# A change to a kernel

A Trainium2 kernel in raw Bass. Each change is traced through the code before it is run; then its result is given, and at the end why.

## The inputs

From the reference program:

~~~python
D_MODEL = 1024
BATCH = 1
SEQ = 256
DEPTH = 2
D_FF = 2816
DN_HEADS = 4
DN_HEAD_DIM = 128
DN_KEY_DIM = DN_HEADS * DN_HEAD_DIM
DN_VAL_DIM = DN_HEADS * DN_HEAD_DIM
DN_CONV = 4
DN_CHUNK = 64
CV_CHANNELS = 512
CV_KERNEL = 31
MLA_HEADS = 4
MLA_Q_LORA = 384
MLA_KV_LORA = 256
MLA_NOPE = 128
MLA_ROPE = 64
MLA_V = 128
ATTN_BLOCK = 128
ROPE_THETA = 10000.0
N_BRANCHES = 3
DEEPNORM_ALPHA = (2 * DEPTH) ** 0.25
DEEPNORM_BETA = (8 * DEPTH) ** -0.25
NORM_EPS = 1e-5
IN_SIZES = (DN_KEY_DIM, DN_KEY_DIM, DN_VAL_DIM, DN_VAL_DIM, DN_HEADS, DN_HEADS,
            2 * CV_CHANNELS, MLA_Q_LORA, MLA_KV_LORA, MLA_ROPE, N_BRANCHES * D_MODEL)
D_IN = sum(IN_SIZES)
N_MIXERS = 2
CONV_WIDTH = 3
ATTN_GROUPS = ((128, 1), (512, 4), (2048, 16))
N_GROUPS = len(ATTN_GROUPS)
HEADS_PER_GROUP = 5
HEAD_DIM = 64
ATTN_WIDTH = N_GROUPS * HEADS_PER_GROUP * HEAD_DIM
N_EXPERTS = 8
TOP_K = 2
D_FF_EXPERT = 2816
RMS_EPS = 1e-6
N_EVEN = (DEPTH + 1) // 2
N_ODD = DEPTH // 2
def setup_inputs(seed=0):
    out = dict(first_inputs(seed))
    for name, value in second_inputs(seed + 1).items():
        if name != "x":
            out[name + "_2"] = value
    return out
def setup_inputs(seed=0):
    import zlib
    import numpy as np
    out = dict(_drawn_inputs(seed))
    spreads = {}
    factors = {'b_gate': 8.0,
     'dn_a_log': 2.888,
     'dn_norm_w': 18.223,
     'cv_glu_b': 7.794,
     'cv_dw_b': 6.033,
     'cv_ln_g': 8.0,
     'cv_ln_b': 8.0,
     'cv_b_pw2': 4.579,
     'mla_q_norm_w': 8.0,
     'mla_kv_norm_w': 8.0}
    for name, (base, spread) in spreads.items():
        noise = np.random.default_rng([zlib.crc32(name.encode()), seed]).standard_normal(out[name].shape)
        drawn = base * np.exp(spread * noise) if base else spread * noise
        out[name] = jnp.asarray(drawn.astype(out[name].dtype))
    for name, factor in factors.items():
        out[name] = (out[name] * factor).astype(out[name].dtype)
    return out
~~~

## The kernel

This version passes the check below. Parts that the changes do not touch are left out, as marked.

~~~python
from contextlib import ExitStack
import numpy as np
import concourse.bass as bass
from concourse import mybir
F32 = mybir.dt.float32
F32R = mybir.dt.float32r
I32 = mybir.dt.int32
ALU = mybir.AluOpType
ACT = mybir.ActivationFunctionType
AX = mybir.AxisListType
P = 128
SEQ, D, DEPTH = 256, 1024, 2
TT = SEQ // P
KD = D // P
FF, FSTEP = 2816, 256
NS = FF // FSTEP
FB = FSTEP // P
# ... lines 18 to 22 left out
QB, KVB = QL // P, KVL // P
ALPHA = (2 * DEPTH) ** 0.25
LN_EPS, RMS_EPS, L2_EPS = 1e-5, 1e-6, 1e-6
# ... lines 26 to 31 left out
AH, AD, AG, AJ = 15, 64, 3, 5
AW = AH * AD
# ... lines 34 to 41 left out
LN_LAYER = 3
ROW_GATE, ROW_CONV, ROW_GLU, ROW_DWB, ROW_LNG, ROW_LNB, ROW_PW, ROW_QN, ROW_KVN, ROWS = (
# ... lines 44 to 71 left out
E_WIDTH, E_STEPS = 512, 6
# ... lines 73 to 98 left out
def build(nc, a, out):
    with ExitStack() as ctx:
        def sb(name, shape, dt=F32):
            return ctx.enter_context(nc.sbuf_tensor(name, shape, dt))
        def sem(name):
            return ctx.enter_context(nc.semaphore(name))
        def v3(tile, at, *dims):
            n = int(np.prod(dims))
            piece = tile[:, at:at + n]
            if len(dims) == 1:
                return piece
            names = "abcd"[:len(dims)]
            return piece.rearrange(f"p ({' '.join(names)}) -> p {' '.join(names)}", **dict(zip(names, dims)))
# ... lines 112 to 119 left out
        H = sb("H", [P, TT, D])
        HT = sb("HT", [P, KD, SEQ])
        ffn_tmp = sb("ffn_tmp", [P, 2 * FB * SEQ])
        row_g = sb("row_g", [P, D])
        row_b = sb("row_b", [P, D])
# ... lines 125 to 145 left out
        moments = sb("moments", [P, TT, 2])
        spread = sb("spread", [P, TT, 2])
        small = sb("small", [P, 328])
        arena_at = nc.sbuf_base
        arena = sb("arena", [P, 21552])
# ... lines 151 to 154 left out
        banks = ctx.enter_context(nc.psum_tensor("banks", [P, 8, 512], F32))
        acc = banks[:, 0:4, :].rearrange("p (t n) c -> p t (n c)", t=TT)
# ... lines 157 to 160 left out
        gate_parts, up_parts, down_parts = parts(6144, 2048, KD, FSTEP), parts(10240, 2048, KD, FSTEP), parts(14336, 2048, FB, D)
        x_parts, unit_parts = parts(2048, 2048, KD, SEQ), parts(0, 512, FB, SEQ)
        last_down_parts, last_unit_parts = parts(6144, 2048, FB, D), parts(10240, 512, FB, SEQ)
# ... lines 164 to 227 left out
        x_norm = v3(arena, 0, TT, D)
# ... lines 229 to 231 left out
        conv_o = v3(arena, 8224, KD, SEQ)
# ... lines 233 to 240 left out
        a_oT = v3(arena, 9728, KD, SEQ)
# ... lines 242 to 257 left out
        gate_row = row_g
# ... lines 259 to 282 left out
        gate_done, up_done, down_done = sem("gate_done"), sem("up_done"), sem("down_done")
        gate_high, up_high, down_high = sem("gate_high"), sem("up_high"), sem("down_high")
        gate_low, up_low, down_low = sem("gate_low"), sem("up_low"), sem("down_low")
        x_high, x_low = sem("x_high"), sem("x_low")
        unit_ready, unit_high = sem("unit_ready"), sem("unit_high")
        silu_done, act_ready, mod_used = sem("silu_done"), sem("act_ready"), sem("mod_used")
        mod_summed, mod_col_done = sem("mod_summed"), sem("mod_col_done")
        panel_in = [sem("panel0_in"), sem("panel1_in")]
        panel_used = sem("panel_used")
        norm_in, param_in = sem("norm_in"), sem("param_in")
        var_ready, std_ready, norm_done = sem("var_ready"), sem("std_ready"), sem("norm_done")
        turned, ht_ready = sem("turned"), sem("ht_ready")
# ... lines 295 to 313 left out
        y_done, y_merged = sem("y_done"), sem("y_merged")
        lora_var, lora_std, lora_norm, lora_turned, lora_ready = (
            sem("lora_var"), sem("lora_std"), sem("lora_norm"), sem("lora_turned"), sem("lora_ready"))
        up_pair, up_taken, qv_done, v_taken, q_rotated = sem("up_pair"), sem("up_taken"), sem("qv_done"), sem("v_taken"), sem("q_rotated")
# ... lines 318 to 324 stand in the diff
        a_pT_done, a_pT_ready, a_o_done, a_o_ready = sem("a_pT_done"), sem("a_pT_ready"), sem("a_o_done"), sem("a_o_ready")
        a_oT_done, a_oT_ready = sem("a_oT_done"), sem("a_oT_ready")
# ... lines 327 to 334 left out
        def expert_done(i, name, before=False):
# ... lines 336 to 338 left out
        def _(sp):
# ... lines 340 to 343 left out
            def gate_load(gate, n, s):
                sp.wait_ge(gate_low, n + s + 1)
                sp.dma_start(gate_w[:], gate[:, :, columns(s % NS if isinstance(s, int) else s)]).then_inc(gate_in, 16)
            def up_load(up, n, s):
                sp.wait_ge(up_low, n + s + 1)
                sp.dma_start(up_w[:], up[:, :, columns(s % NS if isinstance(s, int) else s)]).then_inc(up_in, 16)
            def down_load(down, n, s):
                sp.wait_ge(down_low, n + s + 1)
# ... lines 352 to 380 left out
            def panel_load(pieces, use, parity, l=None):
                sp.wait_ge(panel_used, use + 1)
                at = 0
                for name, r0, nr, c0, cols in pieces:
                    k = -(-nr // P)
                    src = a[name][bass.ds(l, 1), r0:r0 + nr, c0:c0 + cols] if l is not None else a[name][0:1, r0:r0 + nr, c0:c0 + cols]
                    if nr % P:
                        dst = panel[parity][0:nr, at:at + cols]
                        src = src.rearrange("o p n -> p (o n)")
                    else:
                        dst = v3(panel[parity], at, k, cols)
                        src = src.rearrange("o (k p) n -> p (o k) n", p=P)
                    sp.dma_start(dst, src).then_inc(panel_in[parity], 16)
                    at += k * cols
            def norm_loads(which, l):
                sp.dma_start(row_g[:], row(a[which + "_g"][bass.ds(l, 1), :])).then_inc(norm_in, 16)
                sp.dma_start(row_b[:], row(a[which + "_b"][bass.ds(l, 1), :])).then_inc(norm_in, 16)
# ... lines 398 to 423 left out
            with sp.Fori(0, DEPTH) as l:
                n = l * FFN_LAYER
                mod = a["mod_w_2"][bass.ds(l, 1)]
# ... lines 427 to 447 left out
            def expert_fetch(i, name, sources):
# ... lines 449 to 452 left out
                src = source[:, c.start // P:c.stop // P, :] if name[0] == "d" else source[:, :, c]
                sp.dma_start(expert_tile(name), src).then_inc(expert_in[E_SLOT[name]], 16)
            first = expert(0)
# ... lines 456 to 469 left out
            for t in range(TT):
                sp.wait_ge(out_ready, t + 1)
                sp.dma_start(out[0, t * P:(t + 1) * P, :], H[:, t, :]).then_inc(stored, 16)
# ... lines 473 to 530 left out
        mm = nc.tensor.matmul
# ... lines 532 to 534 left out
        def split_mm(out, w, x, start, stop):
            mm(out, w[0], x[0], start=start, stop=False)
            mm(out, w[0], x[1], start=False, stop=False)
            return mm(out, w[1], x[0], start=False, stop=stop)
        def ffn_in(bank, weights):
            for f in range(FB):
                for k in range(KD):
                    last = split_mm(banks[:, bank, f * SEQ:(f + 1) * SEQ], [w[:, k, f * P:(f + 1) * P] for w in weights],
                                    [v[:, k, :] for v in x_parts], k == 0, k == KD - 1)
            return last
        def ffn_gate(pe, n, s, ffn_in=ffn_in):
            pe.wait_ge(gate_low, n + s + 2)
            pe.wait_ge(silu_done, n + s + 1)
            ffn_in(4, gate_parts).then_inc(gate_done, 1)
        def ffn_up(pe, n, s, ffn_in=ffn_in):
# ... lines 550 to 564 stand in the diff
            ffn_gate(pe, n, 0)
            ffn_up(pe, n, 0)
# ... lines 567 to 577 stand in the diff
                for t in range(TT):
                    last = mm(banks[:, 6 + b // 4, (b % 4) * P:(b % 4 + 1) * P], x_norm[:, t, b * P:(b + 1) * P], pick[:, t, :],
                              start=t == 0, stop=t == TT - 1)
            last.then_inc(gathered, 1)
        def expert_in_pe(pe, i, name, bank, before=False):
# ... lines 583 to 594 left out
        def expert_turn_pe(pe, s, step):
# ... lines 596 to 598 left out
            last.then_inc(turned, 1)
        def expert_down_pe(pe, i, s, step):
            pe.wait_ge(expert_lo, E_BASE + expert_done(i, f"d{s}"))
            pe.wait_ge(act_ready, step + 1)
            w = expert_parts(f"d{s}")
            blocks = expert_cols(s) // P
            for c in range(2):
# ... lines 606 to 608 left out
                if s == E_STEPS - 1 and c == 0:
                    last.then_inc(down_done, 1)
            last.then_inc(expert_used, 1)
        def expert_pe(pe, i, final=False):
# ... lines 613 to 649 left out
        def turn_h(pe, done):
            for t in range(TT):
                pe.wait_ge(norm_done, done + t + 1)
                for half in range(2):
# ... lines 654 to 656 left out
                    last.then_inc(turned, 1)
        act_fn = nc.scalar.activation
        def panel_high(act, n, s, landed_, done, tile, weights, high):
            act.wait_ge(landed_, (n + s) * 16 + 16)
            act.wait_ge(done, n + s + 1)
            for half in halves(tile):
                act_fn(weights[0][:, half, :], tile[:, half, :], ACT.Copy).then_inc(high, 1)
        def halves(tile):
            k = tile.shape[1] // 2
            return slice(0, k), slice(k, 2 * k)
# ... lines 667 to 675 left out
        def turned_act(act, before):
            for t in range(TT):
                act.wait_ge(turned, before + 2 * t + 2)
                act_fn(x_parts[0][:, :, t * P:(t + 1) * P], turned_tile(t), ACT.Copy).then_inc(x_high, 1)
        def x_high_act(act, x=x_parts, width=SEQ):
            act.drain()
            for half in halves(HT):
                act_fn(x[0][:, half, :], HT[:, half, 0:width], ACT.Copy).then_inc(x_high, 1)
        def silu_act(act, n, s, width):
            act.wait_ge(gate_done, n + s + 2)
            act.wait_ge(unit_ready, n + s + 1)
            act_fn(ffn_tmp[:, 0:width], banks[:, 4, 0:width], ACT.Silu).then_inc(silu_done, 1)
        def ffn_act(act, n):
            def step(s, final=False):
# ... lines 690 to 697 left out
                act_fn((last_unit_parts if final else unit_parts)[0], act_t, ACT.Copy).then_inc(unit_high, 1)
# ... lines 699 to 702 left out
        def expert_high_act(act, i, name):
# ... lines 704 to 707 left out
            tile, high = expert_tile(name), expert_high(name)
            for half in halves(tile):
                act_fn(high[:, half, :], tile[:, half, :], ACT.Copy).then_inc(expert_hi, 1)
        def expert_silu_act(act, i, s, step, width):
            act.wait_ge(expert_used, E_BASE + expert_done(i, f"g{s}"))
            act.wait_ge(unit_ready, step + 1)
            act_fn(ffn_tmp[:, 0:width], banks[:, 4, 0:width], ACT.Silu).then_inc(silu_done, 1)
        def expert_unit_act(act, s, step):
            blocks = expert_cols(s) // P
            act.wait_ge(turned, E_TURNED + step + 1 - E_AT)
            act_fn(slot_unit_parts[0][:, 0:blocks, :], banks[:, 3, 0:blocks * P].rearrange("p (f c) -> p f c", f=blocks),
                   ACT.Copy).then_inc(unit_high, 1)
        def expert_act(act, i, weigh_act, gathered_act, slots_act, last=False):
# ... lines 721 to 730 left out
            final = E_STEPS - 1
# ... lines 732 to 737 left out
            expert_unit_act(act, final, at + final)
            if not last:
                expert_high_act(act, i, "u0")
            slots_act(i)
            if not last:
# ... lines 743 to 750 stand in the diff
                act.wait_ge(turned, before + i + 1)
                act_fn(HT[:, 4 * half:4 * half + 4, t * P:(t + 1) * P],
                       banks[:, (6, 4)[t] + half, :].rearrange("p (b c) -> p b c", b=4), ACT.Copy).then_inc(ht_ready, 1)
        tt, ts, stt = nc.vector.tensor_tensor, nc.vector.tensor_scalar, nc.vector.scalar_tensor_tensor
# ... lines 755 to 765 left out
        def panel_low(dve, n, s, high, tile, weights, low):
            for i, half in enumerate(halves(tile)):
                dve.wait_ge(high, (n + s) * 2 + i + 1)
# ... lines 769 to 776 left out
        def x_low_vec(dve, f, x=x_parts, width=SEQ):
            for i, half in enumerate(halves(HT)):
                dve.wait_ge(x_high, f * 2 + i + 1)
                tt(x[1][:, half, :], HT[:, half, 0:width], x[0][:, half, :].bitcast(F32), ALU.subtract).then_inc(x_low, 1)
        def turned_vec(dve, f):
            for t in range(TT):
                c = slice(t * P, (t + 1) * P)
                dve.wait_ge(x_high, f * 2 + t + 1)
                tt(x_parts[1][:, :, c], turned_tile(t), x_parts[0][:, :, c].bitcast(F32), ALU.subtract).then_inc(x_low, 1)
        def unit_vec(dve, n, s, width):
            dve.wait_ge(silu_done, n + s + 2)
            dve.wait_ge(up_done, n + s + 2)
            tt(v3(ffn_tmp, FB * SEQ, width), ffn_tmp[:, 0:width], banks[:, 5, 0:width], ALU.mult).then_inc(unit_ready, 1)
        def ffn_vec(dve, n, m=None):
            def step(s, final=False):
                if not final:
                    gate_vec(dve, n, s + 1)
                if m is not None and not final:
                    mod_vec(dve, m, s + 1, bass.ds(s * MOD_COLS + MOD_COLS, MOD_COLS))
                elif m is not None:
# ... lines 797 to 806 stand in the diff
                dve.wait_ge(unit_high, n + s + 1)
                tt(units[1], act_t, units[0].bitcast(F32), ALU.subtract).then_inc(act_ready, 1)
            up_vec(dve, n, 0)
            if m is not None:
                mod_vec(dve, m, 0, slice(0, MOD_COLS))
            with dve.Fori(0, NS - 1) as s:
                step(s)
            step(NS - 1, True)
        def expert_low_vec(dve, i, name):
            tile, rest, high = expert_tile(name), expert_tile(name, True), expert_high(name)
# ... lines 817 to 820 left out
        def expert_unit_vec(dve, i, s, step, width):
            dve.wait_ge(silu_done, step + 2)
            dve.wait_ge(expert_used, E_BASE + expert_done(i, f"u{s}"))
            tt(ffn_tmp[:, E_WIDTH:E_WIDTH + width], ffn_tmp[:, 0:width], banks[:, 5, 0:width], ALU.mult).then_inc(unit_ready, 1)
        def expert_rest_vec(dve, s, step):
            blocks = expert_cols(s) // P
            dve.wait_ge(unit_high, step + 1)
            tt(slot_unit_parts[1][:, 0:blocks, :], banks[:, 3, 0:blocks * P].rearrange("p (f c) -> p f c", f=blocks),
               slot_unit_parts[0][:, 0:blocks, :].bitcast(F32), ALU.subtract).then_inc(act_ready, 1)
        def expert_vec(dve, i, last=False):
# ... lines 831 to 839 left out
            final = E_STEPS - 1
            expert_rest_vec(dve, final - 1, at + final - 1)
            expert_low_vec(dve, i, f"d{final}")
            expert_unit_vec(dve, i, final, at + final, expert_cols(final))
# ... lines 844 to 846 left out
            expert_rest_vec(dve, final, at + final)
            if not last:
# ... lines 849 to 876 stand in the diff
                return panel[use % 2]
# ... lines 878 to 881 left out
            def project(tile, c, bank, half):
                for k in range(KD):
                    last = mm(bank[:, half * SEQ:(half + 1) * SEQ], tile[:, k, c:c + P], HT[:, k, :], start=k == 0, stop=k == KD - 1)
                return last
            def projection(use, first_pair):
                tile = v3(panel_ready(use), 0, KD, PANEL)
                for j in range(2):
# ... lines 889 to 892 left out
                    if j == 1:
                        pe.drain().then_inc(panel_used, 1)
# ... lines 895 to 914 left out
            pe.drain().then_inc(panel_used, 1)
# ... lines 916 to 919 left out
            pe.drain().then_inc(panel_used, 1)
# ... lines 921 to 926 left out
            pe.drain().then_inc(panel_used, 1)
# ... lines 928 to 1031 left out
            for c in range(4):
# ... lines 1033 to 1042 left out
                src = v_new if c else u_tok
# ... lines 1044 to 1057 left out
            pe.drain().then_inc(panel_used, 1)
# ... lines 1059 to 1067 left out
            pe.drain().then_inc(panel_used, 1)
# ... lines 1069 to 1090 left out
            for j in range(4):
                pe.wait_ge(y_merged, l * 12 + 4 + j + 1)
                src, w, kb = (cqT, uq_h, QB) if j < 2 else (ckvT, ukv_h, KVB)
# ... lines 1094 to 1099 left out
            pe.drain().then_inc(panel_used, 1)
# ... lines 1101 to 1120 left out
            for h in range(HEADS):
                for i in range(3):
                    src = first_s[:, h, :] if i == 0 else second_s[:, h, (i - 1) * P:i * P]
# ... lines 1124 to 1132 left out
            tile = v3(panel_ready(17), 0, HEADS, D)
            pe.wait_ge(mo_ready, l + 1)
            for j in range(4):
                out_pairs(tile, moT, HEADS, j, 2, mo_ready, l + 1)
# ... lines 1137 to 1151 stand in the diff
            def flat(ap):
                return ap.rearrange("p a b -> p (a b)")
            def gate_pair(i):
                act.wait_ge(pair_done, l * 22 + i)
                for half in range(2):
                    b = 2 * (i - 11) + half
                    last = act_fn(gates[:, b, :], banks[:, 4 + i % 4, half * SEQ:(half + 1) * SEQ], ACT.Sigmoid,
                                  bias=pcol[:, ROW_GATE + b:ROW_GATE + b + 1])
# ... lines 1160 to 1167 left out
            for i in range(6, 10):
                act.wait_ge(pair_done, l * 22 + i + 1)
                for half in range(2):
                    b = 2 * (i - 6) + half
                    dst = glu_a[:, b, :] if b < CB else glu_s[:, b - CB, :]
                    last = act_fn(dst, banks[:, 4 + i % 4, half * SEQ:(half + 1) * SEQ], ACT.Identity if b < CB else ACT.Sigmoid,
                                  bias=pcol[:, ROW_GLU + b:ROW_GLU + b + 1])
# ... lines 1175 to 1198 left out
            act_fn(soft_n, soft_n, ACT.Ln, bias=1.0).then_inc(gate_log, 1)
            act.wait_ge(tok_var, l + 1)
            act_fn(tok_sum, tok_sum, ACT.Sqrt, bias=L2_EPS).then_inc(tok_std, 1)
# ... lines 1202 to 1253 left out
            for b in range(CB):
                last = act_fn(cvT[:, b, :], banks[:, 6 + b // 2, (b % 2) * SEQ:(b % 2 + 1) * SEQ], ACT.Silu,
                              scale=pcol[:, ROW_LNG + b:ROW_LNG + b + 1], bias=pcol[:, ROW_LNB + b:ROW_LNB + b + 1])
# ... lines 1257 to 1299 left out
        def mixer_vec(dve, l):
# ... lines 1301 to 1320 left out
            for j in range(TAPS):
                dve.drain()
                for b in range(CB):
                    w = dwcol[:, CB * j + b:CB * j + b + 1]
                    src = glu_pad[:, b, 2 + j:2 + j + SEQ]
# ... lines 1326 to 1436 left out
            for c in range(4):
# ... lines 1438 to 1457 left out
                last.then_inc(y_merged, 1)
# ... lines 1459 to 1471 left out
            def merge(j, first_y, first_gate):
# ... lines 1473 to 1476 left out
                tt(m, m, branch, ALU.add).then_inc(y_merged, 1)
# ... lines 1478 to 1501 left out
            for j in range(2):
                src = banks[:, 4 + 3 * j, 0:SEQ].rearrange("p (h c) -> p h c", h=2)
                tt(first_s[:, j::2, :], src, mask, ALU.add)
                src = banks[:, 5 + j, :].rearrange("p (h c) -> p h c", h=2)
# ... lines 1506 to 1513 left out
            nc.vector.reciprocal(s_sum, s_sum)
            dve.drain()
            tt(first_s, first_s, wide(s_sum[:, 0:4], HEADS, P), ALU.mult)
# ... lines 1517 to 1523 stand in the diff
        PAIRS, TAKEN = DEPTH * 22, DEPTH * 23
        @block.tensor
        def _(pe):
            for s in (gate_done, up_done, down_done):
                pe.drain().then_inc(s, 1)
            pe.drain().then_inc(panel_used, 2)
# ... lines 1530 to 1537 left out
            with pe.Fori(0, DEPTH) as l:
# ... lines 1539 to 1543 left out
                mixer_pe(pe, l)
                turn_h(pe, l * 6 + 4)
# ... lines 1546 to 1558 stand in the diff
                last.then_inc(grow_done, 1)
                pe.wait_ge(ht_ready, 4 * (DEPTH + 1 + j))
                pe.wait_ge(grow_ready, j + 1)
            def panel_ready(use):
                pe.wait_ge(panel_in[use % 2], landed_second(use))
                return panel[use % 2]
            norm_pe(0)
            for use in range(6):
                tile = v3(panel_ready(use), 0, KD, PANEL)
                for j in range(2):
# ... lines 1569 to 1571 left out
                    for half in range(2):
                        c = (2 * j + half) * P
                        for k in range(KD):
                            last = mm(banks[:, 4 + i % 4, half * SEQ:(half + 1) * SEQ], tile[:, k, c:c + P], HT[:, k, :],
                                      start=k == 0, stop=k == KD - 1)
                    last.then_inc(pair_done, 1)
                pe.drain().then_inc(panel_used, 1)
# ... lines 1579 to 1591 stand in the diff
            for i in range(12):
                use, t = 8 + i // 2, i % 2
                cols = min(PANEL, 2 * AW - PANEL * (i // 2)) if i < 8 else AW // 2
                tile = v3(panel_ready(use), 0, KD, cols)
                if i >= 4:
                    pe.wait_ge(pair_taken, TAKEN + 8 + i - 3)
                for k in range(KD):
                    last = mm(banks[:, 4 + i % 4, 0:cols], HT[:, k, t * P:(t + 1) * P], tile[:, k, :], start=k == 0, stop=k == KD - 1)
                last.then_inc(pair_done, 1)
                if t == 1:
                    pe.drain().then_inc(panel_used, 1)
# ... lines 1603 to 1638 left out
            for q in range(4):
                for half in range(2):
                    b = 2 * q + half
                    n = min(P, AW - b * P)
                    for t in range(TT):
# ... lines 1644 to 1659 stand in the diff
                    last = mm(banks[:, 6, t * NE:(t + 1) * NE], HT[:, k, t * P:(t + 1) * P], router[:, k, :], start=k == 0, stop=k == KD - 1)
            last.then_inc(route_done, 1)
# ... lines 1662 to 1679 left out
        def _(act):
# ... lines 1681 to 1685 left out
            act_fn(small[:, 320:324], banks[:, 0, 160:164], ACT.Copy).then_inc(col_ready, 1)
# ... lines 1687 to 1689 left out
            with act.Fori(0, DEPTH) as l:
# ... lines 1691 to 1694 left out
                std_act(act, l * LN_LAYER + 1, 4 * LN_EPS)
                ht_act(act, l * 12 + 4)
                mixer_act(act, l)
                std_act(act, l * LN_LAYER + 2, LN_EPS)
                gate_act(act, n + NS, 0)
                turned_act(act, l * 12 + 8)
# ... lines 1701 to 1712 stand in the diff
                    for half in range(2):
                        b = 2 * q + half
# ... lines 1715 to 1720 stand in the diff
                last.then_inc(grow_ready, 1)
            norm_act(0)
            for i in range(8):
# ... lines 1724 to 1732 stand in the diff
                act.wait_ge(pair_done, PAIRS + 12 + i + 1)
                use, t = i // 2, i % 2
                cols = min(PANEL, 2 * AW - PANEL * use) if i < 8 else AW // 2
                dst = a_qk[:, t, use * PANEL:use * PANEL + cols] if i < 8 else a_v[:, t, (use - 4) * cols:(use - 3) * cols]
                act_fn(dst, banks[:, 4 + i % 4, 0:cols], ACT.Copy).then_inc(pair_taken, 1)
# ... lines 1738 to 1753 left out
            for q in range(4):
                act.wait_ge(a_oT_done, q + 1)
                blocks_act(a_oT, 4 + q, q).then_inc(a_oT_ready, 1)
# ... lines 1757 to 1759 left out
            def gathered_act(i):
                act.wait_ge(gathered, i + 1)
                for b in range(KD):
                    last = act_fn(HT[:, b, 0:P], banks[:, 6 + b // 4, (b % 4) * P:(b % 4 + 1) * P], ACT.Identity,
                                  scale=mod_scale[:, b:b + 1], bias=mod_col[:, 72 + b:73 + b])
                last.then_inc(x_ready, 1)
                x_high_act(act, slot_x_parts, P)
            def slots_act(i):
                act.wait_ge(down_done, i + FFNS * NS + 2)
                act_fn(slot_out[:, 0:512], banks[:, 0, :], ACT.Copy)
                act.wait_ge(expert_used, E_BASE + expert_done(i, "d5"))
                act_fn(slot_out[:, 512:D], banks[:, 1, :], ACT.Copy).then_inc(slots_taken, 1)
            def weigh_act(i):
                act.wait_ge(weigh_turned, i + 1)
                act_fn(weighT.rearrange("p t c -> p (t c)"), banks[:, 2, 0:SEQ], ACT.Copy).then_inc(weigh_taken, 1)
# ... lines 1775 to 1786 left out
        def _(dve):
# ... lines 1788 to 1790 left out
            dve.drain().then_inc(norm_done, TT)
# ... lines 1792 to 1827 left out
            with dve.Fori(0, DEPTH) as l:
                n = l * FFN_LAYER
# ... lines 1830 to 1864 stand in the diff
            for i in range(4):
                two = slice(2 * i, 2 * i + 2)
                dve.wait_ge(pair_done, PAIRS + 8 + i + 1)
                tt(v_pad[:, two, 4:260], banks[:, 4 + i, :].rearrange("p (a b) -> p a b", a=2), c_conv[:, two, :], ALU.mult)
                for j in range(3):
                    dve.drain()
                    for b in (2 * i, 2 * i + 1):
                        w = misc_col[:, 8 + 8 * j + b:9 + 8 * j + b]
                        if j == 0:
                            ts(conv_o[:, b, :], v_pad[:, b, 2:2 + SEQ], w, None, ALU.mult)
                        else:
                            stt(conv_o[:, b, :], v_pad[:, b, 2 + j:2 + j + SEQ], w, conv_o[:, b, :], ALU.mult, ALU.add)
# ... lines 1877 to 1890 stand in the diff
                src = a_qk[:, t, :].rearrange("p (h c) -> p h c", c=AD)
# ... lines 1892 to 1895 left out
                x1, x2 = src[:, :, 0:HALF], src[:, :, HALF:]
# ... lines 1897 to 1937 left out
            for t in range(TT):
                for i, heads in enumerate((8, AH - 8)):
                    c = slice(8 * i * AD, (8 * i + heads) * AD)
# ... lines 1941 to 1948 stand in the diff
            nc.vector.memset(experts_sum, 0.0)
# ... lines 1950 to 1953 left out
            def first_largest(src, top, hot):
                nc.vector.tensor_reduce(top, src, AX.X, ALU.max)
# ... lines 1956 to 2052 left out
            with dve.Fori(0, last_item) as i:
# ... lines 2054 to 2057 left out
                dve.drain()
            expert_vec(dve, last_item, True)
# ... lines 2060 to 2071 stand in the diff
        'cv_w_pw2', 'cv_b_pw2', 'mla_q_norm_w', 'mla_w_uq', 'mla_kv_norm_w', 'mla_w_ukv', 'mla_w_o', 'w_out', 'ln2_g',
        'ln2_b', 'ffn2_w_gate', 'ffn2_w_up', 'ffn2_w_down', 'ln3_g', 'ln3_b', 'c_2', 'positions_2', 'mod_w_2',
# ... lines 2074 to 2090 left out
~~~

## The check

Each version is built for the chip and then run in the instruction-level simulator with its race detector on. The run must end, and the outputs must be finite and agree with the reference within bounds. A version can fail by a data race, a semaphore race, a deadlock, NaN or inf, wrong values, a read of memory that it has not written, or a refusal by the build. The simulator fills memory that was never written with NaN and refuses most reads of bytes that still belong to an earlier tile. The race detector takes semaphore waits and drains, with what follows from them, as order. Queue order serves between TensorE's matmuls and transposes, except in the row-tile case below; on another engine it does not order a compute instruction's write after an earlier compute instruction's read, whatever the distance. It also counts as data races, when nothing orders them, two engines on one PSUM bank and 32-partition quadrant, reads included; two matmuls from different row tiles of one tiling mode into one bank and quadrant; and two Pool instructions in which different Q7 cores both read or both write the same 16 partitions, the cores being counted from each operand's start partition. A wait on an engine's compute instruction covers its earlier compute instructions. Most reads of SBUF or PSUM bytes last written under another tensor's name are refused, padding included.

## Change 1, to the kernel above

~~~diff
--- before.py
+++ after.py
@@ -318,7 +318,7 @@
         rot_turned, rot_ready = sem("rot_turned"), sem("rot_ready")
         score_done, max_ready, exp_ready, prob_ready = sem("score_done"), sem("max_ready"), sem("exp_ready"), sem("prob_ready")
         probT_done, probT_ready, mo_done, mo_ready = sem("probT_done"), sem("probT_ready"), sem("mo_done"), sem("mo_ready")
-        mix_done = sem("mix_done")
+        mix_done, tile_done = sem("mix_done"), sem("tile_done")
         diag_ready, grow_done, grow_ready, conv_ready = sem("diag_ready"), sem("grow_done"), sem("grow_ready"), sem("conv_ready")
         a_rotated, a_turned, a_qk_ready = sem("a_rotated"), sem("a_turned"), sem("a_qk_ready")
         a_scored, a_masked, a_max, a_exp = sem("a_scored"), sem("a_masked"), sem("a_max"), sem("a_exp")
@@ -550,15 +550,29 @@
             pe.wait_ge(up_low, n + s + 2)
             pe.wait_ge(unit_ready, n + s + 1)
             ffn_in(5, up_parts).then_inc(up_done, 1)
+        def down_block(units, weights, f, t, start, stop):
+            for c in range(2):
+                last = split_mm(banks[:, 2 * t + c, :], [u[:, f, t * P:(t + 1) * P] for u in units],
+                                [w[:, f, c * 512:(c + 1) * 512] for w in weights], start, stop)
+            return last
+        def ffn_down_last(pe, n):
+            for t in range(TT):
+                for s, units, weights in ((NS - 2, unit_parts, down_parts), (NS - 1, last_unit_parts, last_down_parts)):
+                    if t == 0:
+                        pe.wait_ge(down_low, n + s + 2)
+                        pe.wait_ge(act_ready, n + s + 1)
+                    for f in range(FB):
+                        last = down_block(units, weights, f, t, False, s == NS - 1 and f == FB - 1)
+                    if t == TT - 1:
+                        last.then_inc(down_done, 1)
+                    elif s == NS - 1:
+                        last.then_inc(tile_done, 1)
         def ffn_down(pe, n, s, first=False, final=False, units=unit_parts, weights=down_parts, width=SEQ):
             pe.wait_ge(down_low, n + s + 2)
             pe.wait_ge(act_ready, n + s + 1)
             for f in range(FB):
                 for t in range(width // P):
-                    for c in range(2):
-                        last = split_mm(banks[:, 2 * t + c, :], [u[:, f, t * P:(t + 1) * P] for u in units],
-                                        [w[:, f, c * 512:(c + 1) * 512] for w in weights],
-                                        first and f == 0, final and f == FB - 1)
+                    last = down_block(units, weights, f, t, first and f == 0, final and f == FB - 1)
             last.then_inc(down_done, 1)
         def ffn_pe(pe, n, f):
             pe.wait_ge(x_low, f * 2 + 2)
@@ -567,11 +581,13 @@
             ffn_gate(pe, n, 1)
             ffn_up(pe, n, 1)
             ffn_down(pe, n, 0, first=True)
-            with pe.Fori(2, NS) as s:
+            with pe.Fori(2, NS - 1) as s:
                 ffn_gate(pe, n, s)
                 ffn_up(pe, n, s)
                 ffn_down(pe, n, s - 1)
-            ffn_down(pe, n, NS - 1, final=True, units=last_unit_parts, weights=last_down_parts)
+            ffn_gate(pe, n, NS - 1)
+            ffn_up(pe, n, NS - 1)
+            ffn_down_last(pe, n)
         def gather_pe(pe, i):
             pe.wait_ge(pick_ready, i + 1)
             for b in range(KD):
@@ -743,8 +759,9 @@
                 expert_high_act(act, i + 1, "g1")
                 expert_silu_act(act, i, 0, at + E_STEPS, E_WIDTH)
         def std_act(act, m, eps):
-            act.wait_ge(var_ready, m)
-            act_fn(spread[:, :, 0], moments[:, :, 1], ACT.Sqrt, bias=eps).then_inc(std_ready, 1)
+            for t in range(TT):
+                act.wait_ge(var_ready, m * TT - TT + t + 1)
+                act_fn(spread[:, t, 0:1], moments[:, t, 1:2], ACT.Sqrt, bias=eps).then_inc(std_ready, 1)
         def ht_act(act, before):
             for i in range(4):
                 t, half = i // 2, i % 2
@@ -797,10 +814,10 @@
                     mod_vec(dve, m, NS, slice(NS * MOD_COLS, 3 * D))
                     dve.drain().then_inc(mod_summed, 1)
                 dve.drain()
-                unit_vec(dve, n, s, FB * SEQ)
                 if final:
                     panel_low(dve, n, s, down_high, down_w, last_down_parts, down_low)
-                else:
+                unit_vec(dve, n, s, FB * SEQ)
+                if not final:
                     up_vec(dve, n, s + 1)
                     down_vec(dve, n, s)
                 units = last_unit_parts if final else unit_parts
@@ -849,28 +866,28 @@
                 expert_low_vec(dve, i, "u0")
                 expert_low_vec(dve, i + 1, "g1")
                 expert_unit_vec(dve, i, 0, at + E_STEPS, E_WIDTH)
-        def layer_norm(dve, m, scale, mod=None):
-            for t in range(TT):
+        def layer_norm(dve, m, scale, whole, mod=None):
+            for t in range(TT):
+                if t == 0:
+                    dve.wait_ge(tile_done, m)
+                else:
+                    dve.wait_ge(*whole)
                 stt(H[:, t, :], H[:, t, :], scale, acc[:, t, :], ALU.mult, ALU.add)
-            dve.drain()
-            for t in range(TT):
+                dve.drain()
                 for half in range(2):
                     nc.vector.bn_stats(stats[:, t, half, :], H[:, t, half * 512:(half + 1) * 512])
-            dve.drain()
-            for t in range(TT):
+                dve.drain()
                 nc.vector.bn_aggr(moments[:, t, :], stats[:, t, :, :])
-            dve.drain().then_inc(var_ready, 1)
-            dve.wait_ge(norm_in, m * 32)
-            for t in range(TT):
+                dve.drain().then_inc(var_ready, 1)
+                dve.wait_ge(norm_in, m * 32)
                 stt(H[:, t, :], H[:, t, :], moments[:, t, 0:1], row_g[:], ALU.subtract, ALU.mult)
-            dve.wait_ge(std_ready, m)
-            nc.vector.reciprocal(spread[:, :, 1], spread[:, :, 0])
-            dve.drain()
-            for t in range(TT):
-                stt(H[:, t, :], H[:, t, :], spread[:, t, 1:2], row_b[:], ALU.mult, ALU.add).then_inc(norm_done, 1)
-                if t == 0 and mod is not None:
+                dve.wait_ge(std_ready, m * TT - TT + t + 1)
+                nc.vector.reciprocal(spread[:, t, 1:2], spread[:, t, 0:1])
+                dve.drain()
+                if t == 1 and mod is not None:
                     dve.wait_ge(mod_col_done, mod + 1)
                     tt(mod_col[:, bass.ds(mod * 24, 24)], banks[:, 4, 0:24], mod_bias[:, bass.ds(mod * 24, 24)], ALU.add)
+                stt(H[:, t, :], H[:, t, :], spread[:, t, 1:2], row_b[:], ALU.mult, ALU.add).then_inc(norm_done, 1)
         def mixer_pe(pe, l):
             def panel_ready(use):
                 pe.wait_ge(panel_in[use % 2], l * LANDED_LAYER[use % 2] + landed(use))
@@ -1137,15 +1154,17 @@
             pe.drain().then_inc(panel_used, 1)
             for i in range(2):
                 tile = v3(panel_ready(18 + i), 0, 4, D)
-                for k in range(4):
-                    if k % 2 == 0:
-                        pe.wait_ge(y_merged, l * 12 + 8 + (4 * i + k) // 2 + 1)
-                    for t in range(TT):
+                for t in range(TT):
+                    for k in range(4):
+                        if t == 0 and k % 2 == 0:
+                            pe.wait_ge(y_merged, l * 12 + 8 + (4 * i + k) // 2 + 1)
                         for c in range(2):
                             last = mm(banks[:, 2 * t + c, :], merged[:, 4 * i + k, t * P:(t + 1) * P], tile[:, k, c * 512:(c + 1) * 512],
                                       start=i == 0 and k == 0, stop=i == 1 and k == 3)
-                pe.drain().then_inc(panel_used, 1)
+                    if i == 1 and t == 0:
+                        last.then_inc(tile_done, 1)
             pe.drain().then_inc(mix_done, 1)
+            pe.drain().then_inc(panel_used, 2)
         def mixer_act(act, l):
             def copy(out, src):
                 return act_fn(out, src, ACT.Copy)
@@ -1517,7 +1536,6 @@
             tt(second_s, second_s, wide(s_sum[:, 4:8], HEADS, SEQ), ALU.mult).then_inc(prob_ready, 1)
             for j in range(4):
                 merge(j, 8, 2 * KD)
-            dve.wait_ge(mix_done, l + 1)
         NORMS = DEPTH * LN_LAYER
         FFN2 = DEPTH * FFN_LAYER
         FFNS = 2 * DEPTH + 1
@@ -1546,13 +1564,14 @@
                 ffn_pe(pe, n + NS, l * 2 + 1)
                 mod_pe(pe, l * 2 + 1)
             def norm_pe(j):
-                pe.wait_ge(norm_done, 2 * (NORMS + 2 + j))
-                for q in range(4):
-                    for half in range(2):
-                        b = 2 * q + half
-                        for t in range(TT):
+                for t in range(TT):
+                    pe.wait_ge(norm_done, 2 * (NORMS + 1 + j) + t + 1)
+                    for q in range(4):
+                        for half in range(2):
+                            b = 2 * q + half
                             last = turn(banks[:, 4 + q, half * SEQ + t * P:half * SEQ + (t + 1) * P], x_norm[:, t, b * P:(b + 1) * P])
-                    last.then_inc(turned, 1)
+                        if t == TT - 1:
+                            last.then_inc(turned, 1)
                 pe.wait_ge(diag_ready, j + 1)
                 for i in range(2):
                     last = mm(banks[:, i, :], ones[:], diag[:, 4 * i:4 * i + 4, :].rearrange("p b c -> p (b c)"), start=True, stop=True)
@@ -1579,13 +1598,15 @@
             pe.wait_ge(conv_ready, 1)
             for i in range(2):
                 tile = v3(panel_ready(6 + i), 0, 4, D)
-                for k in range(4):
-                    for t in range(TT):
+                for t in range(TT):
+                    for k in range(4):
                         for c in range(2):
-                            mm(banks[:, 2 * t + c, :], conv_o[:, 4 * i + k, t * P:(t + 1) * P], tile[:, k, c * 512:(c + 1) * 512],
-                               start=i == 0 and k == 0, stop=i == 1 and k == 3)
-                pe.drain().then_inc(panel_used, 1)
+                            last = mm(banks[:, 2 * t + c, :], conv_o[:, 4 * i + k, t * P:(t + 1) * P], tile[:, k, c * 512:(c + 1) * 512],
+                                      start=i == 0 and k == 0, stop=i == 1 and k == 3)
+                    if i == 1 and t == 0:
+                        last.then_inc(tile_done, 1)
             pe.drain().then_inc(mix_done, 1)
+            pe.drain().then_inc(panel_used, 2)
             norm_pe(1)
             ffn_pe(pe, FFN2, FFNS - 1)
             norm_pe(2)
@@ -1644,16 +1665,17 @@
                         last = turn(banks[0:n, 4 + q, half * SEQ + t * P:half * SEQ + (t + 1) * P], a_o[:, t, b * P:b * P + n])
                 last.then_inc(a_oT_done, 1)
             pe.wait_ge(a_oT_ready, 4)
-            for i in range(2):
-                tile = v3(panel_ready(14 + i), 0, 4, D)
-                for k in range(4):
-                    n = min(P, AW - (4 * i + k) * P)
-                    for t in range(TT):
-                        for c in range(2):
-                            mm(banks[:, 2 * t + c, :], a_oT[0:n, 4 * i + k, t * P:(t + 1) * P], tile[0:n, k, c * 512:(c + 1) * 512],
-                               start=i == 0 and k == 0, stop=i == 1 and k == 3)
-                pe.drain().then_inc(panel_used, 1)
+            tiles = [v3(panel_ready(14 + i), 0, 4, D) for i in range(2)]
+            for t in range(TT):
+                for k in range(KD):
+                    n = min(P, AW - k * P)
+                    for c in range(2):
+                        last = mm(banks[:, 2 * t + c, :], a_oT[0:n, k, t * P:(t + 1) * P], tiles[k // 4][0:n, k % 4, c * 512:(c + 1) * 512],
+                                  start=k == 0, stop=k == KD - 1)
+                if t == 0:
+                    last.then_inc(tile_done, 1)
             pe.drain().then_inc(mix_done, 1)
+            pe.drain().then_inc(panel_used, 2)
             norm_pe(3)
             for t in range(TT):
                 for k in range(KD):
@@ -1701,12 +1723,12 @@
                 ffn_act(act, n + NS)
                 std_act(act, l * LN_LAYER + 3, 4 * LN_EPS)
             def rms_act(j):
-                act.wait_ge(var_ready, NORMS + 1 + j)
                 for t in range(TT):
+                    act.wait_ge(var_ready, (NORMS + j) * TT + t + 1)
                     act_fn(x_norm[:, t, :], H[:, t, :], ACT.Square, accum_out=moments[:, t, 1:2])
-                act.drain()
-                act_fn(spread[:, :, 0], moments[:, :, 1], ACT.Sqrt, scale=1.0 / D, bias=RMS_EPS).then_inc(std_ready, 1)
-            def norm_act(j):
+                    act.drain()
+                    act_fn(spread[:, t, 0:1], moments[:, t, 1:2], ACT.Sqrt, scale=1.0 / D, bias=RMS_EPS).then_inc(std_ready, 1)
+            def norm_act(j, high=False):
                 rms_act(j)
                 for q in range(4):
                     act.wait_ge(turned, 4 * (NORMS + j) + q + 1)
@@ -1715,6 +1737,10 @@
                         last = act_fn(HT[:, b, :], banks[:, 4 + q, half * SEQ:(half + 1) * SEQ], ACT.Identity,
                                       scale=mod_scale[:, b:b + 1], bias=mod_col[:, 24 * j + b:24 * j + b + 1])
                     last.then_inc(ht_ready, 1)
+                    if high and q % 2:
+                        half = halves(HT)[q // 2]
+                        act.drain()
+                        act_fn(x_parts[0][:, half, :], HT[:, half, :], ACT.Copy).then_inc(x_high, 1)
                 act.wait_ge(grow_done, j + 1)
                 for i in range(2):
                     last = act_fn(gate_row[:, i * 512:(i + 1) * 512], banks[:, i, :], ACT.Copy)
@@ -1724,9 +1750,9 @@
                 act.wait_ge(pair_done, PAIRS + i + 1)
                 dst = b_conv if i < 4 else c_conv
                 act_fn(dst[:, 2 * (i % 4):2 * (i % 4) + 2, :], banks[:, 4 + i % 4, :].rearrange("p (a b) -> p a b", a=2), ACT.Copy).then_inc(pair_taken, 1)
-            norm_act(1)
+            act.wait_ge(mix_done, DEPTH + 1)
             gate_act(act, FFN2, 0)
-            x_high_act(act)
+            norm_act(1, True)
             ffn_act(act, FFN2)
             norm_act(2)
             for i in range(12):
@@ -1830,35 +1856,39 @@
                 gate_vec(dve, n, 0)
                 turned_vec(dve, l * 2)
                 ffn_vec(dve, n, l * 2)
-                dve.wait_ge(down_done, n + NS + 1)
-                layer_norm(dve, l * LN_LAYER + 1, 2 * ALPHA, l * 2)
+                layer_norm(dve, l * LN_LAYER + 1, 2 * ALPHA, (down_done, n + NS + 1), l * 2)
                 mixer_vec(dve, l)
-                layer_norm(dve, l * LN_LAYER + 2, ALPHA)
+                layer_norm(dve, l * LN_LAYER + 2, ALPHA, (mix_done, l + 1))
                 gate_vec(dve, n + NS, 0)
                 turned_vec(dve, l * 2 + 1)
                 ffn_vec(dve, n + NS, l * 2 + 1)
-                dve.wait_ge(down_done, n + 2 * NS + 1)
-                layer_norm(dve, l * LN_LAYER + 3, 2 * ALPHA, l * 2 + 1)
-            def norm_vec(j):
-                m = NORMS + 1 + j
-                dve.drain()
+                layer_norm(dve, l * LN_LAYER + 3, 2 * ALPHA, (down_done, n + 2 * NS + 1), l * 2 + 1)
+            def norm_start(j):
                 stt(mod_scale, mod_col[:, 24 * j + 8:24 * j + 16], 1.0, mod_bias[:, 96 + 8 * j:104 + 8 * j], ALU.add, ALU.mult)
-                dve.drain().then_inc(var_ready, 1)
                 for b in range(KD):
                     last = ts(diag[:, b, :], ident[:], mod_col[:, 24 * j + 16 + b:24 * j + 17 + b], None, ALU.mult)
                 last.then_inc(diag_ready, 1)
-                dve.wait_ge(std_ready, m)
-                nc.vector.reciprocal(spread[:, :, 1], spread[:, :, 0])
-                dve.drain()
+            def norm_vec(j):
                 for t in range(TT):
+                    dve.wait_ge(std_ready, (NORMS + j) * TT + t + 1)
+                    nc.vector.reciprocal(spread[:, t, 1:2], spread[:, t, 0:1])
+                    dve.drain()
                     ts(x_norm[:, t, :], H[:, t, :], spread[:, t, 1:2], None, ALU.mult).then_inc(norm_done, 1)
-            def residual(j, src):
+            def residual(j, src, tile=None, whole=None):
                 dve.wait_ge(grow_ready, j + 1)
+                if j + 1 < 4:
+                    norm_start(j + 1)
                 for t in range(TT):
+                    if t == 0 and tile is not None:
+                        dve.wait_ge(tile_done, tile)
+                    if t == 1 and whole is not None:
+                        dve.wait_ge(*whole)
                     tt(x_norm[:, t, :], src[:, t, :], gate_row[:], ALU.mult)
-                dve.drain()
-                for t in range(TT):
+                    dve.drain()
                     tt(H[:, t, :], H[:, t, :], x_norm[:, t, :], ALU.add)
+                    dve.drain().then_inc(var_ready, 1)
+            dve.drain().then_inc(var_ready, TT)
+            norm_start(0)
             norm_vec(0)
             nc.vector.memset(v_pad[:, :, 0:4], 0.0)
             dve.wait_ge(pair_taken, TAKEN + 8)
@@ -1877,14 +1907,12 @@
                 dve.drain()
                 last = tt(conv_o[:, two, :], conv_o[:, two, :], b_conv[:, two, :], ALU.mult)
             last.then_inc(conv_ready, 1)
-            dve.wait_ge(mix_done, DEPTH + 1)
-            residual(0, acc)
+            residual(0, acc, NORMS + 1, (mix_done, DEPTH + 1))
             norm_vec(1)
             gate_vec(dve, FFN2, 0)
             x_low_vec(dve, FFNS - 1)
             ffn_vec(dve, FFN2)
-            dve.wait_ge(down_done, FFN2 + NS + 1)
-            residual(1, acc)
+            residual(1, acc, NORMS + 2, (down_done, FFN2 + NS + 1))
             norm_vec(2)
             dve.wait_ge(pair_taken, TAKEN + 8 + 8)
             for t in range(TT):
@@ -1941,8 +1969,7 @@
                     last = tt(a_o[:, t, c].rearrange("p (h c) -> p h c", c=AD), banks[:, 2 * t + i, 0:heads * AD].rearrange("p (h c) -> p h c", c=AD),
                               wide(a_coef[:, t * AH + 8 * i:t * AH + 8 * i + heads], heads, AD), ALU.mult)
             last.then_inc(a_o_ready, 1)
-            dve.wait_ge(mix_done, DEPTH + 2)
-            residual(2, acc)
+            residual(2, acc, NORMS + 3, (mix_done, DEPTH + 2))
             norm_vec(3)
             for e in range(NE):
                 nc.vector.memset(r_rank[:, e:e + 1], float(NE - e))
@@ -2060,12 +2087,11 @@
             sum_vec(last_item)
             dve.drain()
             residual(3, experts_sum)
-            dve.drain().then_inc(var_ready, 1)
-            dve.wait_ge(std_ready, NORMS + 5)
-            nc.vector.reciprocal(spread[:, :, 1], spread[:, :, 0])
             dve.wait_ge(norm_in, NORMS * 32 + 16)
-            dve.drain()
-            for t in range(TT):
+            for t in range(TT):
+                dve.wait_ge(std_ready, (NORMS + 4) * TT + t + 1)
+                nc.vector.reciprocal(spread[:, t, 1:2], spread[:, t, 0:1])
+                dve.drain()
                 stt(H[:, t, :], H[:, t, :], spread[:, t, 1:2], row_b[:], ALU.mult, ALU.mult).then_inc(out_ready, 1)
 _INS = ['x', 'positions', 'ln1_g', 'ln1_b', 'ffn1_w_gate', 'ffn1_w_up', 'ffn1_w_down', 'w_in', 'b_gate', 'dn_conv_w',
         'dn_a_log', 'dn_dt_bias', 'dn_norm_w', 'dn_w_o', 'cv_glu_b', 'cv_dw_w', 'cv_dw_b', 'cv_ln_g', 'cv_ln_b',
~~~

### Trace

1. Hunks in order.
- New semaphore `tile_done`.
- `down_block` and `ffn_down_last`: the last two down steps go tile by tile (banks 0-1, then 2-3).
- `pe.Fori(2, NS - 1)`, with step NS-1 peeled.
- `std_act`: per tile, `var_ready` and `std_ready` two per norm.
- Final `unit_vec` moves behind `panel_low`.
- `layer_norm`: per tile, waits `tile_done`, then `whole`.
- Mixer, conv and attention output matmuls: t outermost, `panel_used` raised by 2 at the end.
- `norm_pe`: t outermost, banks 4-7.
- `rms_act`: per tile. `norm_act(1, True)` copies x_high itself; `gate_act` moves ahead of it.
- `norm_start` is split off and called in `residual`. `residual` goes per tile through `x_norm` and H. The final norm goes per tile.

2. Do the `tile_done` counts agree? Each layer raises it in FFN1, the mixer and FFN2: 1, 2, 3 for l=0 and 4, 5, 6 for l=1, matching m = l*3+1..3. With NORMS=6, conv makes 7, the last FFN 8 and attention 9. These match `NORMS + 1`, `+ 2`, `+ 3`.

3. `down_done`: in `ffn_down_last` both values of s raise it under `t == TT - 1`, so still twice. The `pe.Fori(2, 10)` body covers gates 2..9 and downs 1..8; the peeled gate 10 and downs 9, 10 complete the 11. No step is lost.

4. The down_done increment for s=NS-2 now follows the t=0 block of s=NS-1, which waits `down_low` for the final panel. Could ACT's final conversion wait for that increment? The step's lines are left out. The destination `last_down_parts` at 6144 lies over `gate_parts`, not over `down_parts`, so nothing printed requires that wait. The same left-out lines decide whether moving `unit_vec` behind `panel_low` closes a cycle. Not guessed.

5. `var_ready` and `std_ready`: the layer norms reach 12. `dve.drain().then_inc(var_ready, TT)` makes 14, so `rms_act(0)` at 13 and 14 passes. `residual(0)` gives 15, 16, wanted by j=1; `residual(3)` gives 21, 22, and the final norm waits `std_ready` 21, 22. Sums agree.

6. PSUM in `layer_norm`: tile 0 reads `acc[:, 0, :]`, banks 0-1, while PE writes banks 2-3; tile 1 waits for `whole`. Bank 4's `mod_col` read now stands in t=1 ahead of the stt that raises `norm_done`. `ht_act` shows that tile 1 turns into banks 4-5, and PE waits for that `norm_done`, which covers the earlier read.

7. `norm_pe(j)` waits 2*(7+j)+t+1: for j=0, 15 and 16, against 2 initial + 12 + 2. It writes banks 0-1 for grow only after the t=1 `norm_done`, which follows both acc reads in `residual`. `turned` still rises four times.

8. Early `norm_start(j + 1)` rewrites `mod_scale` and `diag`. Old readers: ACT's HT copies precede the gate_row copies that raise `grow_ready`, and ACT waited `grow_done` from the matmul reading `diag`. `dve.wait_ge(grow_ready, j + 1)` closes both. Where `diag` lies is left out.

9. Panels: a load of use u waits `panel_used` u+1, with 2 to begin with. Use 15 needs uses 0..13 finished, use 19 needs 0..17; neither needs its partner released. Raising by 2 at the end therefore delays only later loads.

10. `gate_act(FFN2, 0)` before `norm_act(1)` writes 6144 upward, over v_pad/`conv_o` territory (`conv_o` starts at 8224). `act.wait_ge(mix_done, DEPTH + 1)` orders it after PE's conv matmuls, and those followed DVE's `conv_ready`.

11. `residual` now writes `x_norm` before the whole output matmul has ended. Does PE still read those bytes? `x_norm = v3(arena, 0, TT, D)`: tile 0 is arena floats 0..1023, tile 1 is 1024..2047.
- Conv, `residual(0)`: PE reads `conv_o` at 8224..10271. Apart.
- Attention, `residual(2)`: PE reads `a_oT` at 9728..11775. Apart.
- FFN, `residual(1)`: `unit_parts` is `parts(0, 512, FB, SEQ)`, two pieces of FB*SEQ = 512 floats, at 0..511 and 512..1023. These are exactly the bytes of `x_norm` tile 0, with `parts` taken as laying its offsets in the arena. Its body is left out, but offsets up to 18432 fit the 21552 floats and `arena_at` is saved just before.

12. Order of those accesses at the last FFN. PE at t=0 runs s=9 with `unit_parts`, then s=10 with `last_unit_parts`, and raises `tile_done` to 8. PE at t=1 starts again with s=9 and `u[:, f, 128:256]` from `unit_parts`: floats 128..255 and 384..511 of the high piece, and the same columns of the low piece.
DVE in `residual(1)` waits `grow_ready` 2 (long met) and `tile_done` 8, then runs `tt(x_norm[:, 0, :], ...)` over floats 0..1023. The wait that would cover PE's t=1 reads, `(down_done, FFN2 + NS + 1)`, stands under `if t == 1`, behind that write. The removed `dve.wait_ge(down_done, FFN2 + NS + 1)` used to stand ahead of it.

13. Could something else order it? DVE's last waits in `ffn_vec` concern `unit_high`, `silu_done` and `up_done`, all raised before PE's t=1 block. `tile_done` covers t=0 matmuls only; the t=1 matmuls come later on PE's queue. Nothing closes the pair. ACT adds a second case: `rms_act(2)` squares into `x_norm[:, 0, :]` after the t=0 `var_ready`, also without `down_done`.

14. The layers' FFNs escape this, as `layer_norm` works in H and never writes `x_norm`.

15. Weighing: the write against `unit_parts` reads is unordered on every schedule and could also corrupt tile 1 of the last FFN's sum. The possible cycle of step 4 rests on unseen lines and ranks below. The forecast is a data race between DVE's tile-0 write of `x_norm` in `residual(1)` and TensorE's tile-1 reads of `unit_parts`.

Verdict before the run: it fails with a data race (chance of passing: 7 in 100).

### Result

The version failed with a data race.

~~~text
RaceCondition: Single-core race (core 0)
WRITE(arena) without proper synchronization with prior op READ(ffn_arena_49) which is PE instruction #8868, but this WRITE is only synchronized with PE instructions through #8863.
Prior Instruction I-4281 :  PE Matmult out=[dt.float32@banks_set+1536:[[4096, 128], [1, 512]]] in=[dt.float32r@ffn_arena_49_set+16896:[[21552, 128], [1, 512]], dt.float32r@ffn_arena_49_set+128:[[21552, 128], [1, 128]]] start_tensor_calc=False stop_tensor_calc=False tile_size=(128, 128) tile_position=(0, 0) 
Current Instruction I-8444 : DVE TensorTensor wait:S[tile_done]>=8 out=[dt.float32@arena_set:[[21552, 128], [1, 1024]]] in=[dt.float32@banks_set:[[4096, 128], [1, 1024]], dt.float32@row_g_set:[[1024, 128], [1, 1024]]] op=AluOpType.mult 
~~~

## Trying a fix

Steps 11 to 13 found this. DVE I-8444, with `tile_done` >= 8, writes arena 0..1023; PE #8868 reads `ffn_arena_49` from float 128 for tile 1, synchronized only through #8863. The removed `down_done` wait must again precede both scratch writers, DVE's product and ACT's square.

~~~diff
--- before.py
+++ after.py
@@ -1913,5 +1913,6 @@
             x_low_vec(dve, FFNS - 1)
             ffn_vec(dve, FFN2)
-            residual(1, acc, NORMS + 2, (down_done, FFN2 + NS + 1))
+            dve.wait_ge(down_done, FFN2 + NS + 1)
+            residual(1, acc)
             norm_vec(2)
             dve.wait_ge(pair_taken, TAKEN + 8 + 8)
~~~

All matmuls of the last FFN now precede DVE's first write of `x_norm`, and `var_ready` carries that order to ACT's square. Counts stay: `tile_done` still rises to 8 and attention to 9, and `down_done` needs nothing from this residual, so no cycle opens. The other residuals and layer norms keep their split. The remaining risk is later code that the stop hid, chiefly `norm_start(3)` writing `diag`, whose place is left out, beside attention's output matmuls. Chance of passing: 83 in 100.

The patched version passed the check.

The passing run confirms the order for `residual(1)`, and with it for ACT's square; the patched version was not run on a chip. The patch cures the fault but adds more order than needed: `norm_start(2)` now waits for all matmuls too. Tile 0 loses its overlap with tile 1, and nothing waits for `tile_done` 8. The wait "must again precede" is too strong: scratch outside those bytes would also serve.

## Why change 1 failed

The deciding rule comes from the message and the code: a signal covers only work up to it. Before the change, a wait for `down_done` ahead of `residual(1)` protected the bytes. Results on a chip could be wrong: the Trainium skill's architecture page calls unsynced concurrent access by independent engines a real hazard.

The trace in hindsight. Step 12 decided it, on the overlap found in step 11. Step 1 is false on one point: in the mixer and conv output matmuls `for i in range(2)` stays outermost and t only moves outside k, so t is outermost in the attention matmuls alone; the forecast does not rest on it.

Step 10's "over v_pad/`conv_o` territory" rests on left-out lines: `v_pad`'s place and the body of `gate_act`. The high gate piece is 6144 to 8191, below 8224. Step 13's list omits the `down_high` waits in `panel_low`, which also come too early to help. Step 11 assumed that `parts` lies in the arena; the message confirms it.

Step 13's second case, `rms_act(2)` at `var_ready` 17, is ordered in the patched version, since DVE raises that count after its `down_done` wait. Step 4's open cycle is settled for the simulator only, as the patched version keeps those lines and passed.

To carry over. When a whole-result wait is split into per-tile signals, check every scratch buffer the early consumer writes against the operands that the producer's remaining tiles still read, not only against the result banks.
